# A change to a kernel

A Trainium2 kernel in Tile for eight cores. Each change is traced through the code before it is run; then its result is given, and at the end why.

## The inputs

From the reference program:

~~~python
D_MODEL = 4096
BATCH = 1
SEQ = 256
DEPTH = 1
D_MIX = D_MODEL
MLSTM_WIDTH = D_MIX // 2
MLSTM_HEADS = 4
MLSTM_V_DIM = MLSTM_WIDTH // MLSTM_HEADS
MLSTM_QK_DIM = MLSTM_V_DIM // 2
MLSTM_QK_WIDTH = MLSTM_HEADS * MLSTM_QK_DIM
MLSTM_CHUNK = 64
CONV_WIDTH = 4
NSA_WIDTH = D_MIX - MLSTM_WIDTH
NSA_HEAD_DIM = 128
NSA_HEADS = NSA_WIDTH // NSA_HEAD_DIM
NSA_KV_GROUPS = 4
NSA_HPG = NSA_HEADS // NSA_KV_GROUPS
NSA_KV_WIDTH = NSA_KV_GROUPS * NSA_HEAD_DIM
CMP_BLOCK = 32
CMP_STRIDE = 16
SLC_BLOCK = 64
SLC_TOP_N = 16
WINDOW = 512
QUERY_BLOCK = 64
FORCE_BONUS = 1000.0
REL_BUCKETS = 32
REL_MAX_EXACT = REL_BUCKETS // 2
REL_MAX_DISTANCE = 1024
RMS_EPS = 1e-6
NEG_LOGIT = -1e30
SPLIT_SIZES = (
    MLSTM_QK_WIDTH, MLSTM_QK_WIDTH, MLSTM_WIDTH, MLSTM_WIDTH, MLSTM_WIDTH,
    MLSTM_HEADS, MLSTM_HEADS,
    NSA_WIDTH,
    NSA_KV_WIDTH, NSA_KV_WIDTH,
    NSA_KV_WIDTH, NSA_KV_WIDTH,
    NSA_KV_WIDTH, NSA_KV_WIDTH,
    3 * NSA_HEADS,
    NSA_WIDTH,
)
def setup_float32(seed: int = 0) -> dict:
    key = jax.random.key(0)
    ks = jax.random.split(key, 16)
    nrm = jax.random.normal
    f32 = jnp.float32
    return {
        "x": nrm(ks[0], (BATCH, SEQ, D_MODEL), f32),
        "norm_gain": 1.0 + 0.02 * nrm(ks[1], (D_MODEL,), f32),
        "w_in": nrm(ks[2], (D_MODEL, IN_COLS), f32) * D_MODEL ** -0.5,
        "w_conv": nrm(ks[3], (CONV_WIDTH, 2 * MLSTM_QK_WIDTH), f32) * CONV_WIDTH ** -0.5,
        "b_igate": 0.1 * nrm(ks[4], (MLSTM_HEADS,), f32),
        "b_fgate": 3.0 + 0.5 * nrm(ks[5], (MLSTM_HEADS,), f32),
        "mlstm_norm_gain": 1.0 + 0.02 * nrm(ks[6], (MLSTM_WIDTH,), f32),
        "cmp_k_pos": 0.1 * nrm(ks[7], (CMP_BLOCK, NSA_HEAD_DIM), f32),
        "cmp_k_w1": nrm(ks[8], (CMP_BLOCK, NSA_HEAD_DIM, NSA_HEAD_DIM), f32) * (CMP_BLOCK * NSA_HEAD_DIM) ** -0.5,
        "cmp_k_w2": nrm(ks[9], (NSA_HEAD_DIM, NSA_HEAD_DIM), f32) * NSA_HEAD_DIM ** -0.5,
        "cmp_v_pos": 0.1 * nrm(ks[10], (CMP_BLOCK, NSA_HEAD_DIM), f32),
        "cmp_v_w1": nrm(ks[11], (CMP_BLOCK, NSA_HEAD_DIM, NSA_HEAD_DIM), f32) * (CMP_BLOCK * NSA_HEAD_DIM) ** -0.5,
        "cmp_v_w2": nrm(ks[12], (NSA_HEAD_DIM, NSA_HEAD_DIM), f32) * NSA_HEAD_DIM ** -0.5,
        "rel_bias": 0.5 * nrm(ks[13], (REL_BUCKETS, NSA_HEADS), f32),
        "w_out": nrm(ks[14], (D_MIX, D_MODEL), f32) * D_MIX ** -0.5,
        "final_norm_gain": 1.0 + 0.02 * nrm(ks[15], (D_MODEL,), f32),
    }
def setup_float32(seed=0):
    import zlib
    import numpy as np
    out = dict(_drawn_inputs(seed))
    spreads = {}
    factors = {'norm_gain': 3.787,
     'b_igate': 8.0,
     'mlstm_norm_gain': 7.184,
     'cmp_k_pos': 8.0,
     'cmp_k_w1': 2.716,
     'cmp_k_w2': 2.771,
     'cmp_v_pos': 5.289,
     'final_norm_gain': 2.826}
    for name, (base, spread) in spreads.items():
        noise = np.random.default_rng([zlib.crc32(name.encode()), seed]).standard_normal(out[name].shape)
        drawn = base * np.exp(spread * noise) if base else spread * noise
        out[name] = jnp.asarray(drawn.astype(out[name].dtype))
    for name, factor in factors.items():
        out[name] = (out[name] * factor).astype(out[name].dtype)
    return out
def setup_inputs():
    return {k: jnp.asarray(v).astype(jnp.bfloat16) for k, v in setup_float32(0).items()}
~~~

## The kernel

This version passes the check below. Parts that the changes do not touch are left out, as marked.

~~~python
import numpy as np
from concourse import bass, mybir
BF = mybir.dt.bfloat16
F32 = mybir.dt.float32
ACTF = mybir.ActivationFunctionType
ALU = mybir.AluOpType
AX = mybir.AxisListType
KT = 32
KG = 4
EPS = 1e-6
NEG = -1e30
C_MQ, C_MK, C_MV, C_MO, C_MZ, C_MG = 0, 1024, 2048, 4096, 6144, 8192
C_AQ, C_CK, C_CV, C_SK, C_SV, C_WK, C_WV = 8200, 10248, 10760, 11272, 11784, 12296, 12808
C_AG, C_AZ = 13320, 13368
# ... lines 15 to 49 left out
    return np.ascontiguousarray(a).astype(ml_dtypes.bfloat16)
def kernel(tc, ins, outs):
    nc = tc.nc
# ... lines 53 to 58 stand in the diff
    cb_d = nc.inline_tensor(_bf16(_bf16_consts()), name="cbf")
    cf_d = nc.inline_tensor(_f32_consts(), name="cf32")
    oh_np, mk_np = _onehot()
# ... lines 62 to 66 left out
    cp = tc.sbuf_pool(name="cp", bufs=1)
    sp = tc.sbuf_pool(name="sp", bufs=2)
    accp = tc.psum_pool(name="acc", bufs=5)
    wkp = tc.psum_pool(name="wk", bufs=3)
    dp = tc.tile_pool(name="dp", bufs=1, space=bass.MemoryType.DRAM)
    def ps_acc(name):
        return acc.tile([128, 512], F32, name=name, tag="acc")
    def ps_wk(name, dt=F32):
        n = 512 if dt == F32 else 1024
# ... lines 76 to 93 stand in the diff
        grow = cpool.tile([32, 128], BF, name="grow")
        nc.gpsimd.dma_start(out=cb[:], in_=cb_d[:, :])
        nc.gpsimd.dma_start(out=grow[:], in_=ins["norm_gain"][:].rearrange("(j p) -> j p", p=128))
        onesf = cpool.tile([128, 128], F32, name="onesf")
        nc.vector.memset(onesf[:], 1.0)
        mhalf = cpool.tile([128, 2], F32, name="mhalf")
        nc.vector.memset(mhalf[:], -0.5)
        gps = ps_wk("gps", BF)
        nc.tensor.transpose(gps[:, 0:32], grow[:], ident[0:32, 0:32])
        gainT = cpool.tile([128, 32], F32, name="gainT")
        nc.vector.tensor_copy(out=gainT[:], in_=gps[:, 0:32])
        xr = cpool.tile([128, 2, 4096], BF, name="xr", tag="big16")
        xg = cpool.tile([128, KT, 256], BF, name="xg")
        ssq = cpool.tile([128, 2, KG], F32, name="ssq")
        def xload(kg):
            nc.sync.dma_start(
                out=xr[:, :, kg * 1024:(kg + 1) * 1024],
                in_=x[0, :, kg * 1024:(kg + 1) * 1024].rearrange("(i p) n -> p i n", p=128))
        def xpiece(kg):
            for half in range(2):
                tp = ps_wk("xtp", BF)
                for jj in range(4):
                    k = kg * 8 + half * 4 + jj
                    for i in range(2):
                        nc.tensor.transpose(tp[:, jj * 256 + i * 128:jj * 256 + (i + 1) * 128], xr[:, i, k * 128:(k + 1) * 128], ident)
                for jj in range(4):
                    k = kg * 8 + half * 4 + jj
                    src = tp[:, jj * 256:(jj + 1) * 256]
                    if jj % 2 == 0:
                        nc.vector.tensor_scalar(out=xg[:, k, :], in0=src, scalar1=gainT[:, k:k + 1], scalar2=None, op0=ALU.mult)
                    else:
# ... lines 125 to 131 stand in the diff
        Y0 = cpool.tile([128, 4, 256], F32, name="Y0")
        wz = [cpool.tile([128, 8, 512], BF, name=f"wz{i}") for i in range(KG)]
        RB = cpool.tile([128, 256], F32, name="RB")
        rcol = cpool.tile([128, 2], F32, name="rcol")
        identf = cpool.tile([128, 128], F32, name="identf")
        nc.gpsimd.dma_start(out=identf[:], in_=cf_d[:, 512:640])
        def bcast_rows(col, name):
            dg = spool.tile([128, 2, 128], F32, name="dg" + name, tag="dg")
            for i in range(2):
                nc.vector.tensor_scalar(out=dg[:, i, :], in0=identf[:], scalar1=col[:, i:i + 1], scalar2=None, op0=ALU.mult)
            ps = ps_wk("bc" + name)
            nc.tensor.matmul(ps[:, 0:256], lhsT=onesf[:], rhs=dg[:].rearrange("p a b -> p (a b)"), start=True, stop=True)
            return ps
        def emit_rstd():
            mv = spool.tile([128, 2], F32, name="mv", bufs=1)
            nc.vector.tensor_reduce(out=mv[:], in_=ssq[:], axis=AX.X, op=ALU.add)
            nc.vector.tensor_scalar(out=mv[:], in0=mv[:], scalar1=1.0 / 4096, scalar2=EPS, op0=ALU.mult, op1=ALU.add)
            nc.gpsimd.tensor_tensor(out=rcol[:], in0=mv[:], in1=mhalf[:], op=ALU.pow)
            bps = bcast_rows(rcol, "r")
            nc.vector.tensor_copy(out=RB[:], in_=bps[:, 0:256])
        def cm_mms(ps, wt, kg, cols, first, last, off=0):
            for j in range(8):
                for ci, c in enumerate(cols):
                    p = ps[ci // 2]
                    nc.tensor.matmul(
                        p[:, (ci % 2) * 256:(ci % 2) * 256 + 256],
                        lhsT=wt[:, j, c:c + 128],
                        rhs=xg[:, kg * 8 + j, :],
                        start=(first and j == 0 and ci % 2 == 0),
                        stop=(last and j == 7 and (ci % 2 == 1 or ci == len(cols) - 1)),
                    )
        def z_tile(q, name):
            ps = ps_acc(name)
            for kg in range(KG):
                cm_mms([ps], wz[kg], kg, [q * 128], kg == 0, kg == KG - 1)
            return ps
        yT = cpool.tile([128, 4, 256], BF, name="yT")
        wo4 = [cpool.tile([128, 8, 512], BF, name=f"wout{q}") for q in range(4)]
        xs = cpool.tile([128, 2, 512], BF, name="xs")
        fg = cpool.tile([128, 512], BF, name="fg")
        def load_tail():
            for q in range(4):
# ... lines 174 to 188 stand in the diff
            pen = cf[:, 640:768]
            rows = ap.tile([20, 128], BF, name="rows", bufs=1)
            nc.gpsimd.dma_start(out=rows[0:8, :], in_=ins["w_conv"][:, bass.ds(h * 256, 256)].rearrange("w (a p) -> w a p", p=128))
            nc.gpsimd.dma_start(out=rows[8:16, :], in_=ins["w_conv"][:, bass.ds(h * 256 + 1024, 256)].rearrange("w (a p) -> w a p", p=128))
            nc.gpsimd.dma_start(out=rows[16:20, :], in_=ins["mlstm_norm_gain"][bass.ds(h * 512, 512)].rearrange("(a p) -> a p", p=128))
# ... lines 194 to 208 stand in the diff
                wload(nc.sync, wz[kg][:], h * 512 + C_MZ, 512, kg)
            load_tail()
# ... lines 211 to 227 stand in the diff
                        lt = xg[:, k, i * 128:(i + 1) * 128]
                        nc.tensor.matmul(vps[i][:], lhsT=lt, rhs=wv[kg][:, j, :], start=(k == 0), stop=(k == KT - 1))
# ... lines 230 to 236 stand in the diff
                nc.vector.tensor_scalar(out=gs[:, i, :], in0=gp[:, i * 8:i * 8 + 8], scalar1=rcol[:, i:i + 1], scalar2=None, op0=ALU.mult)
            ic = ap.tile([128, 2], F32, name="ic", bufs=1)
            fc = ap.tile([128, 2], F32, name="fc", bufs=1)
            nc.vector.tensor_tensor(out=ic[:].unsqueeze(2), in0=gs[:, :, bass.ds(h, 1)], in1=bif[:, 0:1].unsqueeze(1).to_broadcast([128, 2, 1]), op=ALU.add)
            nc.vector.tensor_tensor(out=fc[:].unsqueeze(2), in0=gs[:, :, bass.ds(h + 4, 1)], in1=bif[:, 1:2].unsqueeze(1).to_broadcast([128, 2, 1]), op=ALU.add)
            fa = ap.tile([128, 2], F32, name="fa", bufs=1)
            nc.scalar.activation(out=fa[:], in_=fc[:], func=ACTF.Abs)
            nc.scalar.activation(out=fa[:], in_=fa[:], func=ACTF.Exp, scale=-1.0)
            nc.scalar.activation(out=fa[:], in_=fa[:], func=ACTF.Ln, bias=1.0)
            nlf = ap.tile([128, 2], F32, name="nlf", bufs=1)
            nc.vector.scalar_tensor_tensor(out=nlf[:], in0=fc[:], scalar=0.0, in1=fa[:], op0=ALU.min, op1=ALU.subtract)
            nc.vector.tensor_scalar(out=nlf[:], in0=nlf[:], scalar1=-1.0, scalar2=None, op0=ALU.mult)
            ib = ap.tile([128, 2, 128], F32, name="ib", bufs=1)
            nb = ap.tile([128, 2, 128], F32, name="nb", bufs=1)
            for i in range(2):
                nc.vector.tensor_scalar(out=ib[:, i, :], in0=onesf[:], scalar1=ic[:, i:i + 1], scalar2=None, op0=ALU.mult)
                nc.vector.tensor_scalar(out=nb[:, i, :], in0=onesf[:], scalar1=nlf[:, i:i + 1], scalar2=None, op0=ALU.mult)
            aps = ps_wk("aps")
            nc.tensor.matmul(aps[:, 0:256], lhsT=nb[:, 0, :], rhs=U[0], start=True, stop=False)
            nc.tensor.matmul(aps[:, 0:256], lhsT=nb[:, 1, :], rhs=U[1], start=False, stop=False)
# ... lines 257 to 269 left out
            nc.vector.tensor_copy(out=abc[:], in_=aps[:])
# ... lines 271 to 274 left out
            nc.scalar.activation(out=em[:], in_=em[:], func=ACTF.Exp)
            dt = ap.tile([128, 384], F32, name="dt", bufs=1)
            nc.vector.tensor_tensor(out=dt[:, 0:128], in0=M[:, 0:128], in1=pen, op=ALU.add)
            nc.vector.tensor_copy(out=dt[:, 128:256], in_=M[:, 128:256])
            nc.vector.tensor_tensor(out=dt[:, 256:384], in0=M[:, 128:256], in1=pen, op=ALU.add)
            nc.scalar.activation(out=dt[:, 0:256], in_=dt[:, 0:256], func=ACTF.Exp, scale=-1.0, bias=acol[:, 0:1])
            nc.scalar.activation(out=dt[:, 256:384], in_=dt[:, 256:384], func=ACTF.Exp, scale=-1.0, bias=acol[:, 1:2])
# ... lines 282 to 288 stand in the diff
                    r = (0 if ct < 2 else 8) + w * 2 + ct % 2
                    return wcol[:, r:r + 1]
                nc.vector.tensor_scalar(out=cv[:], in0=ci[:, 4:260], scalar1=wc(3), scalar2=None, op0=ALU.mult)
                for w in range(3):
                    nc.vector.scalar_tensor_tensor(out=cv[:], in0=ci[:, w + 1:w + 257], scalar=wc(w), in1=cv[:], op0=ALU.mult, op1=ALU.add)
                th = ap.tile([128, 256], F32, name="cth", tag="cth")
                nc.scalar.activation(out=th[:], in_=cv[:], func=ACTF.Tanh, scale=0.5)
                nc.vector.scalar_tensor_tensor(out=qkT[:, ct, :], in0=th[:], scalar=1.0, in1=cv[:], op0=ALU.add, op1=ALU.mult)
            V = ap.tile([128, 2, 512], BF, name="V", bufs=1)
            for i in range(2):
                nc.scalar.activation(out=V[:, i, :], in_=vps[i][:], func=ACTF.Copy, scale=rcol[:, i:i + 1])
            sT = ps_wk("sT")
# ... lines 301 to 305 left out
            nc.vector.scalar_tensor_tensor(out=pT[:], in0=sT[:, 0:384], scalar=1.0 / 64, in1=dt[:], op0=ALU.mult, op1=ALU.mult)
            onesb = ap.tile([128, 128], BF, name="onesb", bufs=1)
            nc.vector.memset(onesb[:], 1.0)
            qn = ps_wk("qn")
            nc.tensor.matmul(qn[:, 0:256], lhsT=onesb[:], rhs=pT[:, 0:256], start=True, stop=False)
            nc.tensor.matmul(qn[:, 128:256], lhsT=onesb[:], rhs=pT[:, 256:384], start=False, stop=True)
            den = ap.tile([128, 256], F32, name="den", bufs=1)
# ... lines 313 to 319 stand in the diff
                nc.tensor.matmul(nps[:, 128:256], lhsT=V[:, 1, q * 128:(q + 1) * 128], rhs=pT[:, 256:384], start=False, stop=True)
                nc.scalar.activation(out=num[:, q, :], in_=nps[:, 0:256], func=ACTF.Copy)
            op_ = [ps_acc("o0"), ps_acc("o1")]
            for kg in range(KG):
                cm_mms(op_, wo[kg], kg, [0, 128, 256, 384], kg == 0, kg == KG - 1)
            u2 = num
            sqb = ap.tile([128, 4, 256], BF, name="sqb", bufs=1)
            rr = ps_wk("rr")
            for q in range(4):
                os_ = ap.tile([128, 256], F32, name="os", tag="zs")
                nc.vector.tensor_tensor(out=os_[:], in0=op_[q // 2][:, (q % 2) * 256:(q % 2) * 256 + 256], in1=RB[:], op=ALU.mult)
                th = ap.tile([128, 256], F32, name="oth", tag="zth")
                nc.scalar.activation(out=th[:], in_=os_[:], func=ACTF.Tanh, scale=0.5)
                nc.vector.scalar_tensor_tensor(out=u2[:, q, :], in0=th[:], scalar=1.0, in1=num[:, q, :], op0=ALU.add, op1=ALU.mult)
                nc.scalar.activation(out=sqb[:, q, :], in_=u2[:, q, :], func=ACTF.Square)
                nc.tensor.matmul(rr[:, 0:256], lhsT=onesb[:], rhs=sqb[:, q, :], start=(q == 0), stop=(q == 3))
            vr = ap.tile([128, 256], F32, name="vr", bufs=1)
            nc.vector.scalar_tensor_tensor(out=vr[:], in0=rr[:, 0:256], scalar=1.0 / 512, in1=den[:], op0=ALU.mult, op1=ALU.add)
# ... lines 338 to 353 stand in the diff
            bm = ap.tile([4, 1024], BF, name="bm", bufs=1)
# ... lines 355 to 388 stand in the diff
                    bps = ps_wk("bvp")
                    nc.tensor.matmul(bps[0:4, :], lhsT=rbias[:], rhs=oh[:, i * 512:(i + 1) * 512], start=True, stop=True)
                    nc.vector.tensor_tensor(out=bv[:, i * 512:(i + 1) * 512], in0=bps[0:4, :], in1=bm[:, i * 512:(i + 1) * 512], op=ALU.add)
                bvd = dpool.tile([4, 1024], BF, name="bvd")
                nc.gpsimd.dma_start(out=bvd[:], in_=bv[:])
# ... lines 394 to 438 stand in the diff
            def score(u):
                b, i, hds = units[u]
                nh = len(hds)
                w = 512 // nh
# ... lines 443 to 449 stand in the diff
                P = ap.tile([128, 512], BF, name="P", tag="P", bufs=3)
                sm = ap.tile([128, 4], F32, name="sm", tag="sm", bufs=4)
                for n, hd in enumerate(hds):
                    nc.scalar.activation(out=P[:, n * w:(n + 1) * w], in_=S[:, n * w:(n + 1) * w], func=ACTF.Exp, bias=nm[:, n:n + 1], accum_out=sm[:, n:n + 1])
                nc.vector.reciprocal(out=sm[:, 0:nh], in_=sm[:, 0:nh])
                nc.vector.tensor_tensor(out=sm[:, 0:nh], in0=sm[:, 0:nh], in1=ggv[:, i, hds[0]:hds[0] + nh, 1 + b], op=ALU.mult)
                for n, hd in enumerate(hds):
                    nc.vector.tensor_scalar(out=P[:, n * w:(n + 1) * w], in0=P[:, n * w:(n + 1) * w], scalar1=sm[:, n:n + 1], scalar2=None, op0=ALU.mult)
                Ps[u] = P
            def turn(u):
# ... lines 460 to 462 left out
                P = Ps.pop(u)
                tp = ps_wk("tp", BF)
                for n, hd in enumerate(hds):
                    for s in range(i + 1):
                        c = (s * nh + n) * 128
                        nc.tensor.transpose(tp[:, c:c + 128], P[:, n * w + s * 128:n * w + s * 128 + 128], ident)
                for s in range(i + 1):
# ... lines 470 to 494 stand in the diff
            def hidden(i):
                hp = ps_wk("hp")
                for l in range(32):
                    nc.tensor.matmul(hp[:, 0:15], lhsT=w1[i][:, l, :], rhs=cpTs[i][:, l, :], start=(l == 0), stop=(l == 31))
                hth = ap.tile([128, 15], F32, name="hth", tag="hth")
                nc.scalar.activation(out=hth[:], in_=hp[:, 0:15], func=ACTF.Tanh, scale=0.5)
                nc.vector.tensor_scalar(out=hth[:], in0=hth[:], scalar1=0.5, scalar2=0.5, op0=ALU.mult, op1=ALU.add)
                ht = ap.tile([128, 15], BF, name="ht", tag="ht")
                nc.vector.tensor_tensor(out=ht[:], in0=hp[:, 0:15], in1=hth[:], op=ALU.mult)
                hT[i] = ht
            kcT = ap.tile([128, 15], BF, name="kcT", bufs=1)
            vc = ap.tile([15, 128], BF, name="vc", bufs=1)
            def second(i):
                kvp = ps_wk("kvp")
                if i == 0:
                    nc.tensor.matmul(kvp[:, 0:15], lhsT=w2[:, 0, :], rhs=hT[0][:], start=True, stop=True)
                    nc.vector.tensor_copy(out=kcT[:], in_=kvp[:, 0:15])
                else:
                    nc.tensor.matmul(kvp[0:15, 0:128], lhsT=hT[1][:], rhs=w2[:, 1, :], start=True, stop=True)
                    nc.vector.tensor_copy(out=vc[:], in_=kvp[0:15, 0:128])
            Pcb = ap.tile([128, 8, 16], BF, name="Pcb", bufs=1)
            def cscore():
                Sc = ps_wk("Sc")
                for i in range(2):
                    for hd in range(4):
                        o = Sc[:, (i * 4 + hd) * 16:(i * 4 + hd) * 16 + 15]
                        nc.tensor.matmul(o, lhsT=QT[:, hd, i * 128:(i + 1) * 128], rhs=kcT[:], start=True, stop=False)
                        nc.tensor.matmul(o, lhsT=Bc[:, hd, i * 128:(i + 1) * 128], rhs=jrev[0:15, 113:128], start=False, stop=True)
                Scv = Sc[:, 0:128].rearrange("p (a n) -> p a n", n=16)[:, :, 0:15]
                cm = ap.tile([128, 8], F32, name="cm", bufs=1)
                nc.vector.tensor_reduce(out=cm[:], in_=Scv, axis=AX.X, op=ALU.max)
                Pc = ap.tile([128, 8, 16], F32, name="Pc", bufs=1)
                nc.vector.tensor_tensor(out=Pc[:, :, 0:15], in0=Scv, in1=cm[:].unsqueeze(2).to_broadcast([128, 8, 15]), op=ALU.subtract)
                nc.scalar.activation(out=Pc[:, :, 0:15], in_=Pc[:, :, 0:15], func=ACTF.Exp)
                cs = ap.tile([128, 8], F32, name="cs", bufs=1)
                nc.vector.tensor_reduce(out=cs[:], in_=Pc[:, :, 0:15], axis=AX.X, op=ALU.add)
                nc.vector.reciprocal(out=cs[:], in_=cs[:])
                for i in range(2):
                    nc.vector.scalar_tensor_tensor(out=cs[:, i * 4:i * 4 + 4], in0=cs[:, i * 4:i * 4 + 4], scalar=tm[:, i:i + 1], in1=ggv[:, i, :, 0], op0=ALU.mult, op1=ALU.mult)
                nc.vector.tensor_tensor(out=Pcb[:, :, 0:15], in0=Pc[:, :, 0:15], in1=cs[:].unsqueeze(2).to_broadcast([128, 8, 15]), op=ALU.mult)
            PcT = ap.tile([15, 8, 128], BF, name="PcT", bufs=1)
            def cturn():
                ctp = ps_wk("ctp", BF)
                for a in range(8):
                    nc.tensor.transpose(ctp[0:15, a * 128:(a + 1) * 128], Pcb[:, a, 0:15], ident)
                nc.vector.tensor_copy(out=PcT[:], in_=ctp[0:15, :].rearrange("p (a t) -> p a t", a=8))
            def values(hp2):
                ops = ps_acc("ops")
                for n in range(2):
                    hd = hp2 * 2 + n
                    for i in range(2):
                        o = ops[:, n * 256 + i * 128:n * 256 + (i + 1) * 128]
                        first = True
                        for b in range(2):
                            for s in range(i + 1):
                                nc.tensor.matmul(o, lhsT=Vt[:, s, b, :], rhs=PT[:, b, i + s, hd, :], start=first, stop=False)
# ... lines 551 to 603 stand in the diff
            fin = [fpool.tile([128, 8, 258], F32, name=f"fin{i}") for i in range(2)]
            fps = [None, None]
            with tc.collective(replica_groups=[list(range(8))], shared_outs=[every[:]], sems=3) as cc:
                s01, s2, s3 = cc.sems
# ... lines 608 to 614 stand in the diff
            def out_mms(i, q):
                for r in range(8):
# ... lines 617 to 623 left out
            with tc.collective(replica_groups=[list(range(8))], shared_outs=[fin[0][:], fin[1][:]], sems=2) as cc:
              for i, s in ((0, cc.sems[0]), (1, cc.sems[1])):
                  yo = fpool.tile([128, 512], F32, name=f"yo{i}")
                  nc.vector.tensor_tensor(out=yo[:], in0=fps[i][:], in1=xs[:, i, :], op=ALU.add)
                  junk = fpool.tile([128, 512], F32, name=f"junk{i}")
                  sq = fpool.tile([128, 1], F32, name=f"fsq{i}")
                  nc.scalar.activation(out=junk[:], in_=yo[:], func=ACTF.Square, accum_out=sq[:])
                  nc.vector.tensor_tensor(out=pay[:, i, 0:256].bitcast(BF), in0=yo[:], in1=fg[:], op=ALU.mult)
                  nc.vector.tensor_copy(out=pay[:, i, 256:257], in_=sq[:])
                  nc.vector.memset(pay[:, i, 257:258], 0.0)
                  cc.remote_dma_broadcast_einops(fin[i][:], pay[:, i, :], remote_sem=s, repeat="R p f -> S p R f")
                  cc.wait_inc(s, 16, acquire=[fin[i][:]])
# ... lines 636 to 647 left out
~~~

## The check

Each version is built for the chip and then run in the instruction-level simulator with its race detector on. The run must end, and the outputs must be finite and agree with the reference within bounds. A version can fail by a data race, a semaphore race, a deadlock, NaN or inf, wrong values, a read of memory that it has not written, or a refusal by the build. The simulator fills memory that was never written with NaN and refuses most reads of bytes that still belong to an earlier tile. Tile gives a tile its slot at its first write; tiles of one tag take their slots in the order in which the code first writes them, while other ready work may be reordered; a deadlock over slots is found when the kernel is built.

## Change 1, to the kernel above

~~~diff
--- before.py
+++ after.py
@@ -53,6 +53,8 @@
     pid = nc.partition_id()
     role = pid % 2
     h = pid // 2
+    hodd = h % 2
+    hhi = pid // 4
     x = ins["x"]
     w_in = ins["w_in"]
     out = outs[0]
@@ -76,18 +78,14 @@
         return wk.tile([128, n], dt, name=name, tag="wk")
     with cp as cpool, sp as spool, accp as acc, wkp as wk, dp as dpool:
         def wtile(pool, name):
-            return pool.tile([128, 8, 512], BF, name=name, tag="w", bufs=6)
+            return pool.tile([128, 8, 512], BF, name=name, tag="w", bufs=4)
         def wload(eng, dst, col, n, kg, a=0, b=8):
             r = kg * 1024
             eng.dma_start(
                 out=dst[:, a:b, :],
                 in_=w_in[r + a * 128:r + b * 128, bass.ds(col, n)].rearrange("(j p) n -> p j n", p=128),
             )
-        def wsteps():
-            for kg, a, b in ((0, 0, 4), (0, 4, 8), (1, 0, 4), (1, 4, 8), (2, 0, 8), (3, 0, 8)):
-                if kg < 2 and a == 4:
-                    xload(kg + 2)
-                yield nc.sync, kg, a, b
+        STEPS = ((0, 0, 4), (0, 4, 8), (1, 0, 4), (1, 4, 8), (2, 0, 8), (3, 0, 8))
         cb = cpool.tile([128, 256], BF, name="cb")
         ident = cb[:, 0:128]
         jrev = cb[:, 128:256]
@@ -125,7 +123,7 @@
                         nc.scalar.activation(out=xg[:, k, :], in_=src, func=ACTF.Copy, scale=gainT[:, k:k + 1])
         def xsq(kg):
             for i in range(2):
-                sq = spool.tile([128, 1024], BF, name="sq", tag="sq")
+                sq = spool.tile([128, 1024], BF, name="sq", tag="sq", bufs=1)
                 nc.scalar.activation(out=sq[:], in_=xr[:, i, kg * 1024:(kg + 1) * 1024], func=ACTF.Square, accum_out=ssq[:, i, kg:kg + 1])
         xload(0)
         xload(1)
@@ -174,15 +172,30 @@
                 nc.sync.dma_start(out=wo4[q][:], in_=ins["w_out"][:, :].rearrange("(b q p) n -> p q b n", q=4, p=128)[:, q, :, :])
             nc.sync.dma_start(out=xs[:], in_=x[0, :, bass.ds(pid * 512, 512)].rearrange("(i p) n -> p i n", p=128))
             nc.sync.dma_start(out=fg[:], in_=ins["final_norm_gain"][bass.ds(pid * 512, 512)].partition_broadcast(128))
-        def z_gate(q, ps):
+        G = cpool.tile([128, 4, 256], F32, name="G")
+        pk = cpool.tile([128, 8, 512], BF, name="pk")
+        nc.gpsimd.memset(pk[:], 0.0)
+        rcv = cpool.tile([128, 8, 512], BF, name="rcv")
+        def z_pre(q, ps):
             zs = spool.tile([128, 256], F32, name="zs", tag="zs")
             nc.vector.tensor_tensor(out=zs[:], in0=ps[:, 0:256], in1=RB[:], op=ALU.mult)
             th = spool.tile([128, 256], F32, name="zth", tag="zth")
             nc.scalar.activation(out=th[:], in_=zs[:], func=ACTF.Tanh, scale=0.5)
-            g = spool.tile([128, 256], F32, name="zg", tag="zg")
-            nc.vector.scalar_tensor_tensor(out=g[:], in0=th[:], scalar=1.0, in1=zs[:], op0=ALU.add, op1=ALU.mult)
-            nc.vector.tensor_tensor(out=yT[:, q, :], in0=g[:], in1=Y0[:, q, :], op=ALU.mult)
+            nc.vector.scalar_tensor_tensor(out=G[:, q, :], in0=th[:], scalar=1.0, in1=zs[:], op0=ALU.add, op1=ALU.mult)
+        def z_fin(q):
+            nc.vector.tensor_tensor(out=yT[:, q, :], in0=G[:, q, :], in1=Y0[:, q, :], op=ALU.mult)
+        vcs = cpool.tile([128, 2], F32, name="vcs")
+        wcol = cpool.tile([128, 20], F32, name="wcol")
+        QT = cpool.tile([128, 4, 256], BF, name="QT")
+        gg = cpool.tile([128, 2, 12], F32, name="gg")
+        Bt = cpool.tile([128, 4, 256], BF, name="Bt")
+        Bc = cpool.tile([15, 4, 256], BF, name="Bc")
+        tm = cpool.tile([128, 2], F32, name="tm")
+        w2 = cpool.tile([128, 2, 128], BF, name="w2")
+        posT = cpool.tile([128, 2, 32], F32, name="posT")
         def mlstm_arm(ap):
+            wg = ap.tile([128, KT, 8], BF, name="wg", bufs=1)
+            nc.gpsimd.dma_start(out=wg[:], in_=w_in[:, C_MG:C_MG + 8].rearrange("(j p) n -> p j n", p=128))
             cf = ap.tile([128, 768], F32, name="cf", bufs=1)
             nc.gpsimd.dma_start(out=cf[:], in_=cf_d[:, :])
             U = [cf[:, 0:256], cf[:, 256:512]]
@@ -194,15 +207,16 @@
             bif = ap.tile([128, 2], BF, name="bif", bufs=1)
             nc.gpsimd.dma_start(out=bif[:, 0:1], in_=ins["b_igate"][bass.ds(h, 1)].partition_broadcast(128))
             nc.gpsimd.dma_start(out=bif[:, 1:2], in_=ins["b_fgate"][bass.ds(h, 1)].partition_broadcast(128))
-            wg = ap.tile([128, KT, 8], BF, name="wg", bufs=1)
-            nc.gpsimd.dma_start(out=wg[:], in_=w_in[:, C_MG:C_MG + 8].rearrange("(j p) n -> p j n", p=128))
             wqk = [wtile(ap, f"wqk{i}") for i in range(KG)]
             wv = [wtile(ap, f"wv{i}") for i in range(KG)]
-            for eng, kg, a, b in wsteps():
-                wload(eng, wqk[kg][:, :, 0:256], h * 256 + C_MQ, 256, kg, a, b)
-                wload(eng, wqk[kg][:, :, 256:512], h * 256 + C_MK, 256, kg, a, b)
-                wload(eng, wv[kg][:], h * 512 + C_MV, 512, kg, a, b)
             wo = [wtile(ap, f"wo{i}") for i in range(KG)]
+            for kg, a, b in STEPS:
+                wload(nc.sync, wqk[kg][:, :, 0:256], h * 256 + C_MQ, 256, kg, a, b)
+                wload(nc.sync, wqk[kg][:, :, 256:512], h * 256 + C_MK, 256, kg, a, b)
+                if kg < 2 and a == 0:
+                    xload(kg + 2)
+            for kg in range(KG):
+                wload(nc.sync, wv[kg][:], h * 512 + C_MV, 512, kg)
             for kg in range(KG):
                 wload(nc.sync, wo[kg][:], h * 512 + C_MO, 512, kg)
             for kg in range(KG):
@@ -211,17 +225,15 @@
             qk = [ps_acc("qk0"), ps_acc("qk1")]
             vps = [ps_acc("v0"), ps_acc("v1")]
             gp = ps_acc("gp")
-            for kg in range(KG):
-                if kg == 0:
-                    xpiece(0)
+            xpiece(0)
+            for kg in range(KG):
                 if kg < 3:
                     xpiece(kg + 1)
-                    if kg == 2:
-                        for g in range(KG):
-                            xsq(g)
-                else:
+                xsq(kg)
+                cm_mms(qk, wqk[kg], kg, [0, 128, 256, 384], kg == 0, kg == KG - 1)
+            for kg in range(KG):
+                if kg == 1:
                     emit_rstd()
-                cm_mms(qk, wqk[kg], kg, [0, 128, 256, 384], kg == 0, kg == KG - 1)
                 for j in range(8):
                     k = kg * 8 + j
                     for i in range(2):
@@ -230,7 +242,6 @@
                         nc.tensor.matmul(gp[:, i * 8:i * 8 + 8], lhsT=lt, rhs=wg[:, k, :], start=(k == 0 and i == 0), stop=(k == KT - 1 and i == 1))
             rps = ps_wk("rps", BF)
             nc.tensor.transpose(rps[:, 0:20], rows[:], ident[0:20, 0:20])
-            wcol = ap.tile([128, 20], F32, name="wcol", bufs=1)
             nc.vector.tensor_copy(out=wcol[:], in_=rps[:, 0:20])
             gs = ap.tile([128, 2, 8], F32, name="gs", bufs=1)
             for i in range(2):
@@ -282,7 +293,7 @@
             qkT = ap.tile([128, 4, 256], BF, name="qkT", bufs=1)
             for ct in range(4):
                 ci = ap.tile([128, 260], F32, name="ci", tag="ci")
-                nc.gpsimd.memset(ci[:, 0:4], 0.0)
+                nc.vector.memset(ci[:, 0:4], 0.0)
                 nc.vector.tensor_tensor(out=ci[:, 4:260], in0=qk[ct // 2][:, (ct % 2) * 256:(ct % 2) * 256 + 256], in1=RB[:], op=ALU.mult)
                 cv = ap.tile([128, 256], F32, name="cv", tag="cv")
                 def wc(w):
@@ -313,7 +324,7 @@
             nc.scalar.activation(out=den[:], in_=qn[:, 0:256], func=ACTF.Abs)
             nc.vector.tensor_tensor(out=den[:], in0=den[:], in1=em[:], op=ALU.max)
             nc.vector.scalar_tensor_tensor(out=den[:], in0=den[:], scalar=4.0 * EPS, in1=den[:], op0=ALU.mult, op1=ALU.mult)
-            num = ap.tile([128, 4, 256], F32, name="num", bufs=1)
+            num = Y0
             for q in range(4):
                 nps = ps_wk("nps")
                 nc.tensor.matmul(nps[:, 0:256], lhsT=V[:, 0, q * 128:(q + 1) * 128], rhs=pT[:, 0:256], start=True, stop=False)
@@ -338,16 +349,18 @@
             vc = ps_wk("vc")
             for i in range(2):
                 nc.tensor.matmul(vc[:, i:i + 1], lhsT=vr[0:1, i * 128:(i + 1) * 128], rhs=onesf[0:1, 0:1], start=(i == 0), stop=(i == 1))
-            vcs = ap.tile([128, 2], F32, name="vcs", bufs=1)
             nc.vector.tensor_copy(out=vcs[:], in_=vc[:, 0:2])
+            for q in range(2):
+                z_pre(q, z_tile(q, "mz"))
+        def mlstm_end(ap):
             r2 = ap.tile([128, 2], F32, name="r2", bufs=1)
             nc.gpsimd.tensor_tensor(out=r2[:], in0=vcs[:], in1=mhalf[:], op=ALU.pow)
             nc.gpsimd.tensor_scalar(out=r2[:], in0=r2[:], scalar1=0.5, scalar2=None, op0=ALU.mult)
             bps = bcast_rows(r2, "m")
             for q in range(4):
-                nc.vector.scalar_tensor_tensor(out=Y0[:, q, :], in0=u2[:, q, :], scalar=wcol[:, 16 + q:17 + q], in1=bps[:, 0:256], op0=ALU.mult, op1=ALU.mult)
-            for q in range(2):
-                z_gate(q, z_tile(q, "mz"))
+                nc.vector.scalar_tensor_tensor(out=Y0[:, q, :], in0=Y0[:, q, :], scalar=wcol[:, 16 + q:17 + q], in1=bps[:, 0:256], op0=ALU.mult, op1=ALU.mult)
+                if q < 2:
+                    z_fin(q)
         def nsa_arm(ap):
             oh = ap.tile([32, 1024], BF, name="oh", bufs=1)
             nc.gpsimd.dma_start(out=oh[:], in_=oh_d[:, :])
@@ -355,34 +368,25 @@
             nc.gpsimd.dma_start(out=bm[:], in_=mk_d[:, :])
             rbias = ap.tile([32, 4], BF, name="rbias", bufs=1)
             nc.gpsimd.dma_start(out=rbias[:], in_=ins["rel_bias"][:, bass.ds(h * 4, 4)])
-            tm = ap.tile([128, 2], F32, name="tm", bufs=1)
             nc.gpsimd.dma_start(out=tm[:], in_=tm_d[:, :])
-            wg = ap.tile([128, KT, 12], BF, name="wg", bufs=1)
-            nc.gpsimd.dma_start(out=wg[:], in_=w_in[:, bass.ds(h * 12 + C_AG, 12)].rearrange("(j p) n -> p j n", p=128))
-            wq = [wtile(ap, f"wq{i}") for i in range(KG)]
-            wkv = [wtile(ap, f"wkv{i}") for i in range(KG)]
-            for eng, kg, a, b in wsteps():
-                wload(eng, wq[kg][:], h * 512 + C_AQ, 512, kg, a, b)
-                for i, c in enumerate((C_SK, C_WK, C_SV, C_WV)):
-                    wload(eng, wkv[kg][:, :, i * 128:(i + 1) * 128], h * 128 + c, 128, kg, a, b)
-            wcp = [ap.tile([128, 2, 8, 256], BF, name=f"wc{i}", tag="w", bufs=6) for i in range(2)]
-            wc = [wcp[kg // 2][:, kg % 2, :, :] for kg in range(KG)]
-            for kg in range(KG):
-                for i, c in enumerate((C_CK, C_CV)):
-                    wload(nc.sync, wc[kg][:, :, i * 128:(i + 1) * 128], h * 128 + c, 128, kg)
-            w2 = ap.tile([128, 2, 128], BF, name="w2", bufs=1)
             pos = ap.tile([32, 2, 128], BF, name="pos", bufs=1)
             for i, nme in enumerate(("k", "v")):
                 nc.gpsimd.dma_start(out=w2[:, i, :], in_=ins[f"cmp_{nme}_w2"][:, :])
                 nc.gpsimd.dma_start(out=pos[:, i, :], in_=ins[f"cmp_{nme}_pos"][:, :])
+            wg = ap.tile([128, KT, 12], BF, name="wg", bufs=1)
+            wa = [wtile(ap, f"wa{i}") for i in range(KG)]
+            wbp = [ap.tile([128, 2, 8, 256], BF, name=f"wb{i}", tag="w", bufs=4) for i in range(2)]
+            wb = [wbp[kg // 2][:, kg % 2, :, :] for kg in range(KG)]
+            wq = [wtile(ap, f"wq{i}") for i in range(KG)]
+            for kg, a, b in STEPS:
+                wload(nc.sync, wa[kg][:], h * 768 + hodd * 256 + C_CK, 512, kg, a, b)
+                wload(nc.sync, wb[kg], h * 768 - hodd * 512 + (C_CK + 512), 256, kg, a, b)
+                if kg < 2 and a == 0:
+                    xload(kg + 2)
+            for kg in range(KG):
+                wload(nc.sync, wq[kg][:], h * 512 + C_AQ, 512, kg)
             for kg in range(KG):
                 wload(nc.sync, wz[kg][:], h * 512 + C_AZ, 512, kg)
-            w1 = [ap.tile([128, 32, 128], BF, name=f"w1{i}", tag="w", bufs=6) for i in range(2)]
-            for i, nme in enumerate(("cmp_k_w1", "cmp_v_w1")):
-                nc.sync.dma_start(out=w1[i][:], in_=ins[nme][:, :, :].rearrange("l d e -> d l e"))
-            load_tail()
-            Bt = ap.tile([128, 4, 256], BF, name="Bt", bufs=1)
-            Bc = ap.tile([15, 4, 256], BF, name="Bc", bufs=1)
             def bias_tables():
                 bv = ap.tile([4, 1024], BF, name="bv", bufs=1)
                 for i in range(2):
@@ -394,45 +398,60 @@
                 ba = bvd[:]
                 nc.gpsimd.dma_start(out=Bt[:], in_=bass.AP(ba.tensor, ba.offset + 512, [[1, 128], [1024, 4], [1, 256]]))
                 nc.gpsimd.dma_start(out=Bc[:], in_=bass.AP(ba.tensor, ba.offset, [[16, 15], [1024, 4], [1, 256]]))
-            qps = [ps_acc("q0"), ps_acc("q1")]
-            kps = [ps_acc("kk")]
-            vps = ps_acc("vv")
-            gp = ps_acc("gp")
-            for kg in range(KG):
-                if kg == 0:
-                    xpiece(0)
+            aps = [ps_acc("a0"), ps_acc("a1"), ps_acc("a2")]
+            xpiece(0)
+            for kg in range(KG):
+                xsq(kg)
                 if kg < 3:
                     xpiece(kg + 1)
-                    if kg == 2:
-                        for g in range(KG):
-                            xsq(g)
                 else:
                     emit_rstd()
+                cm_mms(aps[0:2], wa[kg], kg, [0, 128, 256, 384], kg == 0, kg == KG - 1)
+                cm_mms(aps[2:3], wb[kg], kg, [0, 128], kg == 0, kg == KG - 1)
+            for ci in range(4):
+                nc.vector.tensor_tensor(out=pk[:, 2 * ci + 1, 0:256], in0=aps[ci // 2][:, (ci % 2) * 256:(ci % 2) * 256 + 256], in1=RB[:], op=ALU.mult)
+            for ci in range(2):
+                for g in (ci, ci + 2):
+                    nc.vector.tensor_tensor(out=pk[:, 2 * g + 1, 256:512], in0=aps[2][:, ci * 256:ci * 256 + 256], in1=RB[:], op=ALU.mult)
+            nc.gpsimd.dma_start(out=wg[:], in_=w_in[:, bass.ds(h * 12 + C_AG, 12)].rearrange("(j p) n -> p j n", p=128))
+            bias_tables()
+            pps = ps_wk("pps", BF)
+            for i in range(2):
+                nc.tensor.transpose(pps[:, i * 32:(i + 1) * 32], pos[:, i, :], ident[0:32, 0:32])
+            nc.vector.tensor_copy(out=posT[:], in_=pps[:, 0:64].rearrange("p (a b) -> p a b", a=2))
+            qps = [ps_acc("q0"), ps_acc("q1")]
+            for kg in range(KG):
                 cm_mms(qps, wq[kg], kg, [0, 128, 256, 384], kg == 0, kg == KG - 1)
-                cm_mms(kps, wkv[kg], kg, [0, 128], kg == 0, kg == KG - 1)
-                if kg == 1:
-                    bias_tables()
-                for j in range(8):
-                    k = kg * 8 + j
-                    for i in range(2):
-                        lt = xg[:, k, i * 128:(i + 1) * 128]
-                        nc.tensor.matmul(vps[:, i * 256:(i + 1) * 256], lhsT=lt, rhs=wkv[kg][:, j, 256:512], start=(k == 0 and i == 0), stop=(k == KT - 1 and i == 1))
-                        nc.tensor.matmul(gp[:, i * 12:i * 12 + 12], lhsT=lt, rhs=wg[:, k, :], start=(k == 0 and i == 0), stop=(k == KT - 1 and i == 1))
+            for hd in range(4):
+                nc.vector.scalar_tensor_tensor(out=QT[:, hd, :], in0=qps[hd // 2][:, (hd % 2) * 256:(hd % 2) * 256 + 256], scalar=128.0 ** -0.5, in1=RB[:], op0=ALU.mult, op1=ALU.mult)
+            gp = ps_acc("gp")
+            for k in range(KT):
+                for i in range(2):
+                    nc.tensor.matmul(gp[:, i * 12:i * 12 + 12], lhsT=xg[:, k, i * 128:(i + 1) * 128], rhs=wg[:, k, :], start=(k == 0 and i == 0), stop=(k == KT - 1 and i == 1))
             rhalf = ap.tile([128, 2], F32, name="rhalf", bufs=1)
             nc.vector.tensor_scalar(out=rhalf[:], in0=rcol[:], scalar1=0.5, scalar2=None, op0=ALU.mult)
-            QT = ap.tile([128, 4, 256], BF, name="QT", bufs=1)
-            KTt = ap.tile([128, 2, 256], BF, name="KTt", bufs=1)
+            for i in range(2):
+                nc.scalar.activation(out=gg[:, i, :], in_=gp[:, i * 12:i * 12 + 12], func=ACTF.Tanh, scale=rhalf[:, i:i + 1])
+            nc.vector.tensor_scalar(out=gg[:], in0=gg[:], scalar1=1.0, scalar2=None, op0=ALU.add)
+        def nsa_end(ap):
+            w1 = [ap.tile([128, 32, 128], BF, name=f"w1{i}", bufs=1) for i in range(2)]
+            for i, nme in enumerate(("cmp_k_w1", "cmp_v_w1")):
+                nc.sync.dma_start(out=w1[i][:], in_=ins[nme][:, :, :].rearrange("l d e -> d l e"))
+            load_tail()
+            ggv = gg[:].rearrange("p i (h b) -> p i h b", b=3)
+            wkT = ap.tile([128, 256], BF, name="wkT", bufs=1)
+            nc.vector.tensor_copy(out=wkT[:].unsqueeze(1), in_=rcv[:, bass.ds(hhi * 2 + 5, 1), 256:512])
+            cvT = ap.tile([128, 256], BF, name="cvT", bufs=1)
+            nc.vector.tensor_copy(out=cvT[:].unsqueeze(1), in_=rcv[:, bass.ds(hhi * 2 + 1, 1), 256:512])
+            KTt = [rcv[:, 3, 0:256], wkT[:]]
+            cts = [rcv[:, 1, 0:256], cvT[:]]
             Vt = ap.tile([128, 2, 2, 128], BF, name="Vt", bufs=1)
-            gg = ap.tile([128, 2, 12], F32, name="gg", bufs=1)
-            for b in range(2):
-                nc.vector.tensor_tensor(out=KTt[:, b, :], in0=kps[0][:, b * 256:(b + 1) * 256], in1=RB[:], op=ALU.mult)
-            for hd in range(4):
-                nc.vector.scalar_tensor_tensor(out=QT[:, hd, :], in0=qps[hd // 2][:, (hd % 2) * 256:(hd % 2) * 256 + 256], scalar=128.0 ** -0.5, in1=RB[:], op0=ALU.mult, op1=ALU.mult)
-            for i in range(2):
-                nc.scalar.activation(out=gg[:, i, :], in_=gp[:, i * 12:i * 12 + 12], func=ACTF.Tanh, scale=rhalf[:, i:i + 1])
-                nc.scalar.activation(out=Vt[:, i, :, :].rearrange("p a b -> p (a b)"), in_=vps[:, i * 256:(i + 1) * 256], func=ACTF.Copy, scale=rcol[:, i:i + 1])
-            nc.vector.tensor_scalar(out=gg[:], in0=gg[:], scalar1=1.0, scalar2=None, op0=ALU.add)
-            ggv = gg[:].rearrange("p i (h b) -> p i h b", b=3)
+            def vturn():
+                vp = ps_wk("vp", BF)
+                for i in range(2):
+                    for b, sl in ((0, 5), (1, 7)):
+                        nc.tensor.transpose(vp[:, (i * 2 + b) * 128:(i * 2 + b + 1) * 128], rcv[:, sl, i * 128:(i + 1) * 128], ident)
+                nc.vector.tensor_copy(out=Vt[:].rearrange("p a b d -> p (a b d)"), in_=vp[:, 0:512])
             PT = ap.tile([128, 2, 3, 4, 128], BF, name="PT", bufs=1)
             units = [(b, i, hds) for b in range(2) for i, hds in ((0, (0, 1, 2, 3)), (1, (0, 1)), (1, (2, 3)))]
             Ps = {}
@@ -443,7 +462,7 @@
                 S = ps_acc("S")
                 for n, hd in enumerate(hds):
                     o = S[:, n * w:(n + 1) * w]
-                    nc.tensor.matmul(o, lhsT=QT[:, hd, i * 128:(i + 1) * 128], rhs=KTt[:, b, 0:w], start=True, stop=False)
+                    nc.tensor.matmul(o, lhsT=QT[:, hd, i * 128:(i + 1) * 128], rhs=KTt[b][:, 0:w], start=True, stop=False)
                     nc.tensor.matmul(o, lhsT=jrev, rhs=Bt[:, hd, 256 - w:256], start=False, stop=True)
                 nm = ap.tile([128, 4], F32, name="nm", tag="nm", bufs=4)
                 nc.vector.tensor_reduce(out=nm[:, 0:nh], in_=S[:].rearrange("p (h s) -> p h s", h=nh), axis=AX.X, op=ALU.max, negate=True)
@@ -470,25 +489,17 @@
                     nc.vector.tensor_copy(
                         out=PT[:, b, i + s, hds[0]:hds[0] + nh, :],
                         in_=tp[:, s * nh * 128:(s + 1) * nh * 128].rearrange("p (h t) -> p h t", h=nh))
-            cps = [ps_acc("cc")]
-            def cpart(kg):
-                cm_mms(cps, wc[kg], kg, [0, 128], kg == 0, kg == KG - 1)
             zps = {}
             def zpart(q, kg):
                 if kg == 0:
                     zps[q] = ps_acc("az")
                 cm_mms([zps[q]], wz[kg], kg, [q * 128], kg == 0, kg == KG - 1)
-                if kg == KG - 1:
-                    pass
             hT = [None, None]
-            posT = ap.tile([128, 2, 32], F32, name="posT", bufs=1)
             cpTs = []
             def blocks():
                 for i in range(2):
-                    cT = ap.tile([128, 256], F32, name="cT", tag="cT")
-                    nc.vector.tensor_tensor(out=cT[:], in0=cps[0][:, i * 256:(i + 1) * 256], in1=RB[:], op=ALU.mult)
                     cpT = ap.tile([128, 32, 15], BF, name="cpT", tag="cpT")
-                    ca = cT[:]
+                    ca = cts[i]
                     win = bass.AP(ca.tensor, ca.offset, [list(ca.ap[0]), [1, 32], [16, 15]])
                     nc.vector.tensor_tensor(out=cpT[:], in0=win, in1=posT[:, i, :].unsqueeze(2).to_broadcast([128, 32, 15]), op=ALU.add)
                     cpTs.append(cpT)
@@ -551,53 +562,59 @@
                                 first = False
                         nc.tensor.matmul(o, lhsT=vc[:], rhs=PcT[:, i * 4 + hd, :], start=False, stop=True)
                 nc.scalar.activation(out=Y0[:, hp2 * 2:hp2 * 2 + 2, :], in_=ops[:].rearrange("p (a t) -> p a t", a=2), func=ACTF.Copy, scale=0.25)
-            pps = ps_wk("pps", BF)
-            for i in range(2):
-                nc.tensor.transpose(pps[:, i * 32:(i + 1) * 32], pos[:, i, :], ident[0:32, 0:32])
-            nc.vector.tensor_copy(out=posT[:], in_=pps[:, 0:64].rearrange("p (a b) -> p a b", a=2))
-            cpart(0)
-            cpart(1)
+            blocks()
+            vturn()
             score(0)
-            cpart(2)
+            zpart(0, 0)
             score(1)
-            cpart(3)
-            blocks()
+            zpart(0, 1)
             score(2)
-            zpart(0, 0)
+            hidden(0)
             turn(0)
             score(3)
-            zpart(0, 1)
-            hidden(0)
+            hidden(1)
             turn(1)
+            second(0)
             score(4)
-            hidden(1)
-            second(0)
+            zpart(0, 2)
+            second(1)
             turn(2)
+            cscore()
             score(5)
-            second(1)
-            cscore()
-            zpart(0, 2)
+            zpart(0, 3)
             turn(3)
-            zpart(0, 3)
+            zpart(1, 0)
             turn(4)
-            zpart(1, 0)
+            zpart(1, 1)
             cturn()
-            zpart(1, 1)
             turn(5)
             zpart(1, 2)
             values(0)
             values(1)
             zpart(1, 3)
             for q in range(2):
-                z_gate(q, zps[q])
+                z_pre(q, zps[q])
+                z_fin(q)
+        MS = {mybir.EngineType.SP}
+        MP = {mybir.EngineType.SP, mybir.EngineType.PE}
         with tc.If(role == 0) as cmp:
             with tc.sbuf_pool(name="apm", bufs=2) as ap:
-                with tc.manual_schedule(engines={mybir.EngineType.SP}):
+                with tc.manual_schedule(engines=MS):
                     mlstm_arm(ap)
         with cmp.Else():
             with tc.sbuf_pool(name="apn", bufs=2) as ap:
-                with tc.manual_schedule(engines={mybir.EngineType.SP, mybir.EngineType.PE}):
+                with tc.manual_schedule(engines=MP):
                     nsa_arm(ap)
+        with tc.collective(replica_groups=[list(range(8))], shared_outs=[rcv[:]], sems=1) as cc:
+            inc = cc.remote_dma_broadcast_einops(rcv[:], pk[:], remote_sem=cc.sems[0], rearrange="R P S F -> S P R F")
+            cc.wait_inc(cc.sems[0], inc, acquire=[rcv[:]])
+        with tc.If(role == 0) as cmp:
+            with tc.sbuf_pool(name="apm2", bufs=2, reuse_waits="tile") as ap:
+                mlstm_end(ap)
+        with cmp.Else():
+            with tc.sbuf_pool(name="apn2", bufs=2, reuse_waits="tile") as ap:
+                with tc.manual_schedule(engines=MP):
+                    nsa_end(ap)
         with tc.sbuf_pool(name="fp", bufs=1, reuse_waits="tile") as fpool:
             every = cpool.tile([128, 4, 8, 256], BF, name="every", tag="big16")
             pay = cpool.tile([128, 2, 258], F32, name="pay")
@@ -608,7 +625,8 @@
                 cc.remote_dma_broadcast_einops(every[:, 0:2, :, :], yT[:, 0:2, :], remote_sem=s01, repeat="R p q f -> S p q R f")
                 cc.wait_inc(s01, 16, acquire=[every[:, 0:2, :, :]])
                 for q, s in ((2, s2), (3, s3)):
-                    z_gate(q, z_tile(q, f"z{q}"))
+                    z_pre(q, z_tile(q, f"z{q}"))
+                    z_fin(q)
                     cc.remote_dma_broadcast_einops(every[:, q, :, :], yT[:, q, :], remote_sem=s, repeat="R p f -> S p R f")
                     cc.wait_inc(s, 16, acquire=[every[:, q, :, :]])
             fps = [ps_acc("f0"), ps_acc("f1")]
~~~

### Trace

1. Hunks in order.
   - New scalars `hodd`, `hhi`.
   - Tag "w" goes from 6 to 4 bufs; `wsteps` becomes `STEPS`; `sq` takes bufs=1.
   - `z_gate` splits into `z_pre`/`z_fin` through a new `G`.
   - New `pk` and `rcv` [128,8,512] BF. `vcs`, `wcol`, `QT`, `gg`, `Bt`, `Bc`, `tm`, `w2`, `posT` move to `cpool`.
   - The mLSTM arm reorders loads and loops, and sets `num = Y0`; its tail becomes `mlstm_end`.
   - The NSA arm loads `wa`, `wb`, `wq`, fills `pk`, and leaves scores to `nsa_end`.
   - A collective with one semaphore moves `pk` to `rcv`, between two If pairs.

2. Columns. `wa` starts at `h * 768 + hodd * 256 + C_CK`, with offsets from C_CK of 0, 1024, 1536, 2560 for h=0..3. These are all four groups of CK, SK, SV, WV. `wb` starts at `h * 768 - hodd * 512 + (C_CK + 512)`: 512, 768, 2048, 2304, which are CV groups 0-1, CV 2-3, WK 0-1, WK 2-3. The last end is 10248+3072=13320=C_AG. All 24 tiles are covered once.

3. Does each receiver get its own group? `pk[:, 2 * ci + 1, 0:256]` puts group ci at destination core 2ci+1. `for g in (ci, ci + 2)` puts wb tile ci at both candidate groups. The pattern "R P S F -> S P R F" turns the destination slot into a source slot. Core 5 (h=2, hhi=1) reads CV at `hhi * 2 + 1`=3, from h=1, whose tile 0 is CV group 2. It reads WK at `hhi * 2 + 5`=7, from h=3, tile 0, WK group 2. For core 3 (h=1) these are slots 1 and 5, tile 1. Slots 1, 3, 5, 7 at 0:256 give CK, SK, SV, WV. The largest index is 7, so the indices hold.

4. Unwritten bytes? `nc.gpsimd.memset(pk[:], 0.0)` covers even slots and the mLSTM cores. All eight senders fill `rcv`'s slots, and `cc.wait_inc(cc.sems[0], inc, acquire=[rcv[:]])` stands ahead of the second If. The wait uses the count returned by the transfer, on a semaphore with a single use. The DMA page of the Trainium skill says that only the full increment proves all data landed, and this wait asks for that count. `rcv` has no access before the collective, so an arriving write meets no local reader.

5. Tag "w" with 4 slots, NSA. First writes in SP order: wa0 slot 0, wbp0 slot 1, wa1 slot 2, wa2 slot 3; wbp1 then waits for wa0. Does that cut off an `xload`? `xload(2)` is issued in the kg=0 step and `xload(3)` in the kg=1, a=0 step, both before wa2. PE kg=0 needs pieces 0 and 1 and wa0, wbp0, all issued, so wa0 is released. wa3 needs wa1 or wbp0, last read at kg=1, which needs xpiece(2). wq0..3 wait for the last readers of wa and wb, which precede the wq products in PE order. No cycle appears.

6. mLSTM: wqk0..3 fill the slots, wv0..3 wait for the qk products, and wo0..3 for the v products. The code runs all qk, then all v and gate products, then `op_`. Both late `xload`s precede wqk2. The order is consistent.

7. PSUM acc, 5 banks. NSA: a0, a1, a2, q0, q1 fill them. `gp` needs a0, released by the `pk` evacuation, which needs RB, and `emit_rstd` comes before the kg=3 products on PE. In `nsa_end`, S0, az0, S1..S5, az1, ops, ops: each S is freed by its Exp, and az0, az1 and two ops total four. P has 3 bufs: score(3) follows turn(0), score(5) follows turn(2).

8. Order inside `nsa_end`. hidden(0) and hidden(1) precede second(0) and second(1); `cscore` follows second(0), `cturn` follows `cscore`; `values` follows turn(5) and second(1). zpart runs kg 0..3 for each q. `blocks()` reads `cts[i]` to element 31+16*14=255, inside 256.

9. `vturn`: `rcv[:, sl, i*128:...]` is features by tokens; the transpose gives tokens by features at (i*2+b)*128, matching `Vt` [i, b, d]. BF goes to a BF PSUM tile in contiguous even runs, the form in which the PSUM page of the Trainium skill says each element lands at its own address.

10. `num = Y0`: `nps` fills all four q, u2 updates each in place, and `mlstm_end` multiplies in place with one PSUM input, `bps`. `vcs`, `wcol` and `G[:, 0:2]` are written in the arm under role 0 and read under role 0. `QT`, `gg`, `Bt`, `Bc`, `tm`, `w2`, `posT` are likewise written under role 1 before `nsa_end`. The gpsimd `pow` touches SBUF only.

11. Space, bytes per partition. cpool: `xr`, `xg` 32768; `wz`, `wo4` 65536; `pk`, `rcv` 16384; `Y0`, `G` 8192; the rest about 17408; total about 140288. spool about 8224. mLSTM pool: w 32768, other printed tiles and widths inferred for the hidden ones about 31296. The sum is near 212576 against the SBUF page's roughly 208 KiB (212992) of the Trainium skill. Relative to the passing code, +27648-128-16384-4096-4096=+2944. Several tiles are declared in lines left out, so the exact total cannot be formed; it appears to fit with little to spare.

12. Precision: CK and CV now round to BF before the position is added; `cpT` was BF anyway, so the shift is small.

13. Forecast. Index maps, slot order and the wait all close. The riskiest new access is the read of `rcv` in the second If, closed by `cc.wait_inc(cc.sems[0], inc, acquire=[rcv[:]])`. What remains open is the tight mLSTM SBUF total, which could only show up as a build refusal. A pass is expected.

Verdict before the run: it passes the check (chance of passing: 71 in 100).

### Result

The version passed the check.

## Why change 1 passed

A near version read memory that it had not written, or went out of bounds:

~~~text
concourse.bass_interp.WorkerFailure: Worker process crashed during simulation: 2 (exit code 1), 4 (exit code 1), 6 (exit code 1), 8 (exit code 1)
Worker 2 raised RuntimeError: Attempt to read data for sbuf tensor ssq_129 (id: 13) accessed memory that's partially uninitialized
(The other workers' errors are in this exception's `raised`, and on stderr.)
~~~

From that version to this one:

~~~diff
--- before.py
+++ after.py
@@ -402,9 +402,9 @@
             xpiece(0)
             for kg in range(KG):
+                xsq(kg)
                 if kg < 3:
                     xpiece(kg + 1)
                 else:
                     emit_rstd()
-                xsq(kg)
                 cm_mms(aps[0:2], wa[kg], kg, [0, 128, 256, 384], kg == 0, kg == KG - 1)
                 cm_mms(aps[2:3], wb[kg], kg, [0, 128], kg == 0, kg == KG - 1)
~~~

The easiest break is the order of `xsq` and `emit_rstd` in the NSA arm. `emit_rstd` reduces the whole of `ssq` [128, 2, 4]. `xsq(kg)` writes only `ssq[:, i, kg:kg + 1]` for the two values of i, so all four calls must precede the reduction in the code. Tile orders a read behind the writes traced before it; a write traced afterwards is held behind the read.

Here `xsq(kg)` opens each trip, so at kg=3 columns 0 to 3 are written before the `else` branch calls `emit_rstd()`. In the near version `xsq(kg)` stood after that branch: at kg=3 only columns 0, 1 and 2 existed, and 2 of the 8 values per partition were unwritten. The message says exactly this: "sbuf tensor ssq_129" is "partially uninitialized". Workers 2, 4, 6 and 8 fail. If the workers are counted from one, they are the cores with `pid` 1, 3, 5 and 7, which run `nsa_arm`. The mLSTM arm is safe because its `emit_rstd()` runs in the second loop, after all four `xsq` calls.

The rule comes from the checker (a reduction that reads unwritten bytes is refused) and from Tile's tracking in code order. The other new exposure, `rcv`, is closed by `acquire=[rcv[:]]`: the declaration itself holds no engine, but later reads of `rcv` on that core wait for the count.

On a chip. No chip run of this version is shown, and a pass in the simulator leaves that open.

The trace in hindsight. The forecast was right, but no step checked the writers of `ssq`. Step 7 came nearest with "`emit_rstd` comes before the kg=3 products on PE", and used it only for bank release. Steps 3 and 4 closed the exchange correctly: group indices, zero-filled `pk`, acquired `rcv`. Step 11 is false in "=+2944": `r2` also leaves the mLSTM pool, 32 bytes padded, so the growth is 27648-160-16384-4096-4096 = 2912. Its "about 31296" rested on left-out lines; the result settles that doubt, since the build accepted the space.

To carry over. When a loop fills a statistic one column per trip and a final-trip branch reduces all columns, check that the last column's write stands before that branch in the code, separately in each role's arm.
